# A change to a kernel

A Trainium2 kernel in Tile for eight cores. Each change is traced through the code before it is run; then its result is given, and at the end why.

## The inputs

From the reference program:

~~~python
D_MODEL = 2048
BATCH = 1
SEQ = 512
DEPTH = 1
GRID_W = 64
ROPE_THETA = 10000.0
Q_BLOCK = 128
EPS = 1e-6
HEAD_DIM = 128
HA = 8
HKV = 2
G_A = HA // HKV
HB = 8
QK_NOPE = 128
QK_ROPE = 64
V_DIM = 128
KV_RANK = 512
QK_B = QK_NOPE + QK_ROPE
W_QA = HA * HEAD_DIM
W_KA = HKV * HEAD_DIM
W_VA = HKV * HEAD_DIM
W_QB = HB * QK_B
W_CKV = KV_RANK
W_KPE = QK_ROPE
W_IN = W_QA + W_KA + W_VA + W_QB + W_CKV + W_KPE
MIX_A = HA * HEAD_DIM
MIX_B = HB * V_DIM
MIX_W = MIX_A + MIX_B
D_FF = 4 * D_MODEL
N_MOD = 6
kernel_name = "hybrid_gqa_mla_axialrope_block"
_drawn_inputs = setup_float32
def setup_float32(seed: int = 0) -> dict:
    key = jax.random.key(0)
    ks = jax.random.split(key, 20)
    f = jnp.float32
    def w(k, shape, fan_in):
        return jax.random.normal(k, shape, f) * (fan_in ** -0.5)
    def gain(k, shape):
        return 1.0 + 0.05 * jax.random.normal(k, shape, f)
    L = DEPTH
    return {
        "x": jax.random.normal(ks[0], (BATCH, SEQ, D_MODEL), f),
        "c": jax.random.normal(ks[1], (BATCH, D_MODEL), f),
        "w_ada": w(ks[2], (L, D_MODEL, N_MOD * D_MODEL), D_MODEL),
        "b_ada": 0.02 * jax.random.normal(ks[3], (L, N_MOD * D_MODEL), f),
        "g_pre_attn": gain(ks[4], (L, D_MODEL)),
        "w_in": w(ks[5], (L, D_MODEL, W_IN), D_MODEL),
        "g_q_a": gain(ks[6], (L, HEAD_DIM)),
        "g_k_a": gain(ks[7], (L, HEAD_DIM)),
        "g_ckv": gain(ks[8], (L, KV_RANK)),
        "w_kv_b": w(ks[9], (L, KV_RANK, HB * (QK_NOPE + V_DIM)), KV_RANK),
        "g_out_a": gain(ks[10], (L, MIX_A)),
        "g_out_b": gain(ks[11], (L, MIX_B)),
        "w_out": w(ks[12], (L, MIX_W, D_MODEL), MIX_W),
        "g_post_attn": gain(ks[13], (L, D_MODEL)),
        "g_pre_mlp": gain(ks[14], (L, D_MODEL)),
        "w_mlp_in": w(ks[15], (L, D_MODEL, D_FF), D_MODEL),
        "w_mlp_out": w(ks[16], (L, D_FF, D_MODEL), D_FF),
        "g_post_mlp": gain(ks[17], (L, D_MODEL)),
    }
def setup_float32(seed=0):
    import zlib
    import numpy as np
    out = dict(_drawn_inputs(seed))
    spreads = {}
    factors = {'g_pre_attn': 7.518,
     'g_q_a': 8.0,
     'g_k_a': 8.0,
     'g_ckv': 3.505,
     'g_out_a': 3.224,
     'g_out_b': 3.352}
    for name, (base, spread) in spreads.items():
        noise = np.random.default_rng([zlib.crc32(name.encode()), seed]).standard_normal(out[name].shape)
        drawn = base * np.exp(spread * noise) if base else spread * noise
        out[name] = __import__('jax').numpy.asarray(drawn.astype(out[name].dtype))
    for name, factor in factors.items():
        out[name] = (out[name] * factor).astype(out[name].dtype)
    return out
def setup_inputs():
    return {k: jnp.asarray(v).astype(jnp.bfloat16) for k, v in setup_float32(0).items()}
~~~

## The kernel

This version passes the check below. Parts that the changes do not touch are left out, as marked.

~~~python
import numpy as np
import ml_dtypes
import concourse.bass as bass
from concourse import mybir
BF = mybir.dt.bfloat16
F32 = mybir.dt.float32
ALU = mybir.AluOpType
ACT = mybir.ActivationFunctionType
AX = mybir.AxisListType
RG = [list(range(8))]
ALL = ("core_a", "core_b", "hbm")
EPS = 1e-6
def input_shard_spec():
    return {
        "w_kv_b": (None, None, ALL),
        "w_mlp_in": (None, None, ALL),
        "w_mlp_out": (None, ALL, None),
    }
def _rope_np(dim):
# ... lines 20 to 22 left out
    inv = np.float32(10000.0) ** (-np.arange(0, half, 2, dtype=np.float32) / np.float32(half))
    ar, ac = row[:, None] * inv, col[:, None] * inv
    ang = np.concatenate([ar, ar, ac, ac], axis=-1).astype(np.float32)
    def lay(a):
        return a.reshape(4, 128, dim).transpose(1, 0, 2).reshape(128, 4 * dim)
    return lay(np.cos(ang)).astype(np.float32), lay(np.sin(ang)).astype(np.float32)
def kernel(tc, ins, outs):
    nc = tc.nc
    V, S, G, T = nc.vector, nc.scalar, nc.gpsimd, nc.tensor
    out = outs[0]
    def gate(later, *earlier, sync=True):
        kind = mybir.DependencyClass.Sync if sync else mybir.DependencyClass.NoSync
        for e in earlier:
            tc.add_manual_dep(later.ins, e.ins.name, mybir.DependencyInfo(kind, mybir.DependencyReason.DATA), reason="pace")
    p = np.arange(128)
    ident = np.eye(128, dtype=np.float32)
    selY = np.zeros((128, 2, 32), np.float32)
    for t in range(2):
        for i in range(16):
            selY[np.arange(8) * 16 + i, t, t * 16 + i] = 1
    selB = np.zeros((128, 2, 128), np.float32)
    for r in range(2):
        for m in range(128):
            selB[2 * (m // 32) + r, r, m] = 1
    selX = np.zeros((8, 128, 2, 32), np.float32)
    for k in range(8):
        for t in range(2):
            for i in range(16):
                selX[k, 16 * k + i, t, 16 * t + i] = 1
    cb = np.concatenate([ident, selY.reshape(128, -1), selB.reshape(128, -1)], 1).astype(ml_dtypes.bfloat16)
    hh = (p[:, None] % 32 == p[None, :] % 32).astype(np.float32)
    cosA, sinA = _rope_np(128)
    cosB, sinB = _rope_np(64)
    cf = np.concatenate([np.full((128, 1), 1 / 16, np.float32), hh], 1).astype(np.float32)
    ctab = np.concatenate([cosA, sinA, cosB, sinB], 1).astype(np.float32)
    d_cb = nc.inline_tensor(cb, name="c_bf")
    d_cf = nc.inline_tensor(cf, name="c_f32")
    d_tab = nc.inline_tensor(ctab, name="c_tab")
    d_sx = nc.inline_tensor(selX.reshape(1024, 64).astype(ml_dtypes.bfloat16), name="c_selx")
    pid = nc.sync.partition_id()
    pidg = nc.gpsimd.partition_id()
    import contextlib
    es = contextlib.ExitStack()
    with es:
        sb = es.enter_context(tc.sbuf_pool(name="sb", bufs=1))
        ovp = es.enter_context(tc.sbuf_pool(name="ov", bufs=1))
        psp = es.enter_context(tc.psum_pool(name="ps", bufs=1))
        K = 1024
        def ov(shape, dt, name, kb):
            return ovp.tile(shape, dt, name=name, tag=name, offset=int(kb * K))
        def st(shape, dt=BF, name=None, tag=None, bufs=1):
            return sb.tile(shape, dt, name=name, tag=tag or name, bufs=bufs)
        def ps(name, shape, dt=F32, tag="acc"):
            return psp.tile(shape, dt, name=name, tag=tag, bufs={"acc": 4, "tp": 2, "sm": 2}[tag])
        def xchg(pairs, stream, **kw):
            with tc.collective(replica_groups=RG, shared_outs=[o[:] for o, _ in pairs], sems=len(pairs), stream=stream) as cc:
                incs = [cc.remote_dma_broadcast_einops(o[:], i, remote_sem=s, **kw) for (o, i), s in zip(pairs, cc.sems)]
                trig = list(cc.triggers)
                for (o, _), s, n in zip(pairs, cc.sems, incs):
# ... lines 82 to 87 stand in the diff
        consb = st([128, 448], BF, "consb")
        consf = st([128, 129], F32, "consf")
        wa = ins["w_ada"][0].rearrange("(p j) n -> p j n", j=16)
        ada1 = [ov([128, 4, 512], BF, f"ada1_{k}", 64 + 4 * k) for k in range(4)]
        bsl = st([128, 6], BF, "bsl")
        ba = ins["b_ada"][0]
        for k in range(4):
            DS(out=ada1[k][:, :, 0:256], in_=wa[:, 4 * k:4 * k + 4, bass.ds(pid * 256, 256)])
            DS(out=ada1[k][:, :, 256:512], in_=wa[:, 4 * k:4 * k + 4, bass.ds(pid * 256 + 2048, 256)])
            if k == 0:
                DS(out=consf[:, 0:1], in_=d_cf[:, 0:1])
                DS(out=bsl[:, 0:2], in_=ba[bass.ds(pid * 256, 256)].rearrange("(j p) -> p j", p=128))
                DS(out=bsl[:, 2:4], in_=ba[bass.ds(pid * 256 + 2048, 256)].rearrange("(j p) -> p j", p=128))
                DS(out=bsl[:, 4:6], in_=ins["g_pre_attn"][0, bass.ds(pid * 256, 256)].rearrange("(j p) -> p j", p=128))
                DS(out=consb[:, 0:128], in_=d_cb[:, 0:128])
        x = ov([128, 4, 2048], BF, "x", 0)
        xin = ins["x"][0].rearrange("(t p) d -> p t d", p=128)
        xl = [DS(out=x[:, t, :], in_=xin[:, t, :]) for t in range(4)]
        eps = st([128, 1], F32, "eps")
        V.memset(eps[:], EPS)
        ones = st([128, 128], BF, "ones")
        V.memset(ones[:], 1.0)
        identb = consb[:, 0:128]
        selYb = consb[:, 128:192].rearrange("p (t m) -> p t m", t=2)
        selBb = consb[0:8, 192:448].rearrange("p (r m) -> p r m", r=2)
        hhf = consf[:, 1:129]
        s16 = consf[:, 0:1]
        def rstd(o, ss, n, w):
            tmp = st([128, w], F32, "rstdtmp%d" % w, bufs=2)
            S.activation(tmp[:], ss, ACT.Ln, bias=eps[:, 0:1], scale=1.0 / n)
            S.activation(o, tmp[:], ACT.Exp, scale=-0.5)
        ca = st([128, 16], F32, "ca")
        ce = st([128, 16], F32, "ce")
        V.tensor_scalar(ce[:], ct[:], -1.0, 80.0, ALU.mult, ALU.min)
        S.activation(ce[:], ce[:], ACT.Exp)
        V.tensor_scalar(ce[:], ce[:], 1.0, None, ALU.add)
        V.reciprocal(ce[:], ce[:])
        V.tensor_tensor(ca[:], ce[:], ct[:], ALU.mult)
        chi = st([128, 16], BF, "chi")
        clo = st([128, 16], BF, "clo")
        V.tensor_copy(chi[:], ca[:])
        V.tensor_tensor(clo[:], ca[:], chi[:], ALU.subtract)
        crep = st([128, 16, 32], BF, "crep")
        V.tensor_copy(crep[:, :, 0:16], chi[:].unsqueeze(2).broadcast_to([128, 16, 16]))
        V.tensor_copy(crep[:, :, 16:32], clo[:].unsqueeze(2).broadcast_to([128, 16, 16]))
        def matvec(tiles, name):
            acc = ps("mv_" + name, [128, 512], tag="sm")
            for k in range(4):
                for q in range(4):
                    T.matmul(acc[32 * q:32 * q + 32, :], lhsT=crep[:, 4 * k + q, :], rhs=tiles[k][:, q, :],
                             start=(k == 0), stop=(k == 3))
# ... lines 139 to 145 stand in the diff
        modp = st([128, 4], F32, "modp")
        V.tensor_tensor(modp[:], mps[:], bsl[:, 0:4], ALU.add)
# ... lines 148 to 153 stand in the diff
        W = ov([128, 16, 520], BF, "W", 96)
        wi = ins["w_in"][0].rearrange("(c p) n -> p c n", p=128)
        for k in range(2):
            cs = slice(8 * k, 8 * k + 8)
            for d in (DS(out=W[:, cs, 0:64], in_=wi[:, cs, bass.ds(pid * 64 + 1024, 64)]),
# ... lines 159 to 205 stand in the diff
            T.matmul(bps[:], lhsT=shrep[c], rhs=W[:, c, 0:136], start=(c == 0), stop=(c == 15))
            for t in range(4):
                T.matmul(psS[t][:], lhsT=xT[:, c, 128 * t:128 * t + 128], rhs=W[:, c, 0:136], start=(c == 0), stop=(c == 15))
        bias = st([128, 456], F32, "bias")
        S.copy(bias[:, 0:136], bps[:])
# ... lines 211 to 229 stand in the diff
            if first is not None:
                gate(d, first)
            if len(big) >= 3:
                gate(d, big[-3])
            big.append(d)
# ... lines 235 to 240 stand in the diff
            for k in range(4):
                for mm in range(2):
                    off = 2048 * (2 + 2 * gcp + mm)
                    bulk(out=tiles[k][:, :, 256 * mm:256 * mm + 256], in_=wa[:, 4 * k:4 * k + 4, bass.ds(pid * 256 + off, 256)])
            ada2.append(tiles)
        brow = ov([1, 4, 256], BF, "brow", 155)
        grow = ov([1, 3, 256], BF, "grow", 157)
        for k, m in enumerate((2, 3, 4, 5)):
            gate(DS(out=brow[:, k, :], in_=ba[bass.ds(pid * 256 + 2048 * m, 256)].unsqueeze(0)), big[-4])
        for k, nm in enumerate(("g_post_attn", "g_pre_mlp", "g_post_mlp")):
            gate(DS(out=grow[:, k, :], in_=ins[nm][0, bass.ds(pid * 256, 256)].unsqueeze(0)), big[-4])
        gate(DS(out=consb[:, 128:448], in_=d_cb[:, 128:448]), big[-4])
# ... lines 253 to 261 stand in the diff
            bulk(out=W1[c // 4][:, 2 * (c % 4):2 * (c % 4) + 2, :], in_=w1in[:, 2 * c:2 * c + 2, :])
        W2 = [ov([128, 4, 2048], BF, f"W2_{k}", 16 * k) for k in range(2)]
        w2in = ins["w_mlp_out"][0].rearrange("(c p) n -> p c n", p=128)
# ... lines 265 to 279 stand in the diff
            E.tensor_tensor(a[:], src, ctab_, ALU.mult)
            E.tensor_tensor(b[:], src, stab_, ALU.mult)
            f = D // 4
            av = a[:].rearrange("p t (h w f) -> p (t h) w f", w=2, f=f)
            bv = b[:].rearrange("p t (h w f) -> p (t h) w f", w=2, f=f)
# ... lines 285 to 295 stand in the diff
        kpf = st([128, 4, 64], F32, "kpf")
# ... lines 297 to 302 stand in the diff
            S.activation(junk[:, 0:128], kaf[:, t, :], ACT.Square, accum_out=ssk[:, t:t + 1])
        rstd(rk[:], ssk[:], 128, 4)
        for t in range(4):
# ... lines 306 to 464 stand in the diff
            hs = st([128, 4, 128], BF, "h2s", bufs=2)
# ... lines 466 to 500 stand in the diff
            of = ov([128, 512], F32, f"of{hf}", 104 + 2 * hf)
            V.scalar_tensor_tensor(of[:], yps[:], ry[:, 0:1], grows[:, 3, :], ALU.mult, ALU.mult)
            ob = ov([128, 512], BF, f"ob{hf}", 108 + hf)
            V.tensor_tensor(ob[:], of[:], x1s[hf][:], ALU.add)
            og = ov([128, 8, 512], BF, f"og{hf}", (112.5, 134.5)[hf])
            xchg([(og, ob[:])], "o", repeat="R p f -> S p R f")
            for q in range(4):
                for tt in range(2):
                    r0 = 256 * hf + 128 * tt
# ... lines 510 to 524 stand in the diff
~~~

## The check

Each version is built for the chip and then run in the instruction-level simulator with its race detector on. The run must end, and the outputs must be finite and agree with the reference within bounds. A version can fail by a data race, a semaphore race, a deadlock, NaN or inf, wrong values, a read of memory that it has not written, or a refusal by the build. The simulator fills memory that was never written with NaN and refuses most reads of bytes that still belong to an earlier tile. Tile gives a tile its slot at its first write; tiles of one tag take their slots in the order in which the code first writes them, while other ready work may be reordered; a deadlock over slots is found when the kernel is built.

## Change 1, to the kernel above

~~~diff
--- before.py
+++ after.py
@@ -82,6 +82,8 @@
                     cc.wait_inc(s, n, acquire=[o[:]])
             return trig
         nc.scalar.preload_act_table_set("natural_log_exp_and_others")
+        ET = mybir.EngineType
+        es.enter_context(tc.manual_schedule(engines={ET.PE, ET.Activation, ET.DVE, ET.Pool}))
         DS = nc.sync.dma_start
         ct = st([128, 16], BF, "ct")
         DS(out=ct[:], in_=ins["c"][0, :].rearrange("(p j) -> p j", j=16))
@@ -139,7 +141,31 @@
             rows = st([128, 512], F32, "mvrows")
             V.tensor_copy(rows[:], acc[:])
             return rows
+        n_ev = [0]
+        def evac(o, i, scale=None, e=None):
+            n_ev[0] += 1
+            if e == "S" or (e is None and n_ev[0] % 2):
+                if scale is None:
+                    return S.copy(o, i)
+                return S.activation(o, i, ACT.Copy, scale=scale)
+            if scale is None:
+                return V.tensor_copy(o, i)
+            return V.tensor_scalar(o, i, scale, None, ALU.mult)
+        xT = ov([128, 16, 512], BF, "xT", 16)
+        ssx = st([128, 4], F32, "ssx")
+        rx = st([128, 4], F32, "rx")
+        junkx = ov([128, 2048], BF, "junkx", 32)
+        junk = st([128, 512], BF, "junk")
+        def xsq(t):
+            S.activation(junkx[:], x[:, t, :], ACT.Square, accum_out=ssx[:, t:t + 1])
+        def xtr(t, gs, e):
+            for g in gs:
+                tp = ps("xtp", [128, 4, 128], BF, tag="tp")
+                for c in range(4):
+                    T.transpose(tp[:, c, :], x[:, t, (4 * g + c) * 128:(4 * g + c + 1) * 128], identb)
+                evac(xT[:, 4 * g:4 * g + 4, 128 * t:128 * t + 128], tp[:], e=e[g % len(e)])
         rows = matvec(ada1, "a")
+        xsq(0)
         mps = ps("mps", [128, 4], tag="sm")
         for k in range(4):
             T.matmul(mps[:, k:k + 1], lhsT=rows[:, 128 * k:128 * k + 128], rhs=s16, start=True, stop=True)
@@ -148,6 +174,14 @@
         modw = V.scalar_tensor_tensor(modp[:, 2:4], modp[:, 2:4], 1.0, bsl[:, 4:6], ALU.add, ALU.mult)
         modall = st([128, 8, 4], F32, "modall")
         xchg([(modall, modp[:])], None, repeat="R p f -> S p R f")
+        xtr(0, range(4), "V")
+        xsq(1)
+        xtr(1, range(4), "V")
+        xtr(2, range(4), "SV")
+        xtr(3, range(4), "SV")
+        xsq(2)
+        xsq(3)
+        rstd(rx[:], ssx[:], 2048, 4)
         shbf = st([128, 16], BF, "shbf")
         V.tensor_copy(shbf[:].rearrange("p (r j) -> p r j", j=2), modall[:, :, 0:2])
         shrep = [shbf[:, c:c + 1].broadcast_to([128, 128]) for c in range(16)]
@@ -159,47 +193,24 @@
                       DS(out=W[:, cs, 64:128], in_=wi[:, cs, bass.ds(pid * 64 + 3072, 64)]),
                       DS(out=W[:, cs, 128:136], in_=wi[:, cs, bass.ds(pid * 8 + 3584, 8)])):
                 gate(d, modw)
+        DS(out=W[:, :, 136:264], in_=wi[:, :, bass.ds(pid * 128, 128)])
+        gqk = st([128, 2, 128], BF, "gqk")
+        DS(out=gqk[:, 0, :], in_=ins["g_q_a"][0, :].partition_broadcast(128))
+        DS(out=gqk[:, 1, :], in_=ins["g_k_a"][0, :].partition_broadcast(128))
+        tab = ov([128, 1536], F32, "tab", 112.5)
+        DS(out=tab[:], in_=d_tab[:, :])
         DS(out=W[:, :, 264:520], in_=wi[:, :, bass.ds(pid * 192 + 1536, 256)])
-        lastw = DS(out=W[:, :, 136:264], in_=wi[:, :, bass.ds(pid * 128, 128)])
         gcol = st([128, 2], BF, "gcol")
         DS(out=gcol[:, 0:1], in_=ins["g_out_a"][0, bass.ds(pid * 128, 128)].unsqueeze(1))
         DS(out=gcol[:, 1:2], in_=ins["g_out_b"][0, bass.ds(pid * 128, 128)].unsqueeze(1))
         gckv = st([128, 4], BF, "gckv")
         DS(out=gckv[:], in_=ins["g_ckv"][0].rearrange("(j p) -> p j", p=128))
-        gqk = st([128, 2, 128], BF, "gqk")
-        DS(out=gqk[:, 0, :], in_=ins["g_q_a"][0, :].partition_broadcast(128))
-        DS(out=gqk[:, 1, :], in_=ins["g_k_a"][0, :].partition_broadcast(128))
         gcolf = st([128, 2], F32, "gcolf")
+        gckvf = st([128, 4], F32, "gckvf")
+        for c in range(16):
+            (V if c % 4 != 3 else G).tensor_scalar(xT[:, c, :], xT[:, c, :], modall[:, c // 2, 2 + c % 2:3 + c % 2], None, ALU.mult)
         G.tensor_copy(gcolf[:], gcol[:])
-        gckvf = st([128, 4], F32, "gckvf")
         G.tensor_copy(gckvf[:], gckv[:])
-        tab = ov([128, 1536], F32, "tab", 112.5)
-        ltab = DS(out=tab[:], in_=d_tab[:, :])
-        xT = ov([128, 16, 512], BF, "xT", 16)
-        ssx = st([128, 4], F32, "ssx")
-        rx = st([128, 4], F32, "rx")
-        junkx = ov([128, 2048], BF, "junkx", 32)
-        junk = st([128, 512], BF, "junk")
-        n_ev = [0]
-        def evac(o, i, scale=None):
-            n_ev[0] += 1
-            if n_ev[0] % 2:
-                if scale is None:
-                    return S.copy(o, i)
-                return S.activation(o, i, ACT.Copy, scale=scale)
-            if scale is None:
-                return V.tensor_copy(o, i)
-            return V.tensor_scalar(o, i, scale, None, ALU.mult)
-        for t in range(4):
-            S.activation(junkx[:], x[:, t, :], ACT.Square, accum_out=ssx[:, t:t + 1])
-            for g in range(4):
-                tp = ps("xtp", [128, 4, 128], BF, tag="tp")
-                for c in range(4):
-                    T.transpose(tp[:, c, :], x[:, t, (4 * g + c) * 128:(4 * g + c + 1) * 128], identb)
-                V.tensor_copy(xT[:, 4 * g:4 * g + 4, 128 * t:128 * t + 128], tp[:])
-        rstd(rx[:], ssx[:], 2048, 4)
-        for c in range(16):
-            V.tensor_scalar(xT[:, c, :], xT[:, c, :], modall[:, c // 2, 2 + c % 2:3 + c % 2], None, ALU.mult)
         psS = [ps(f"psS{t}", [128, 136]) for t in range(4)]
         bps = ps("bps", [128, 136], tag="sm")
         for c in range(16):
@@ -211,19 +222,28 @@
         kvs = st([128, 4, 136], BF, "kvs")
         for t in range(4):
             kvw = V.scalar_tensor_tensor(kvs[:, t, :], psS[t][:], rx[:, t:t + 1], bias[:, 0:136], ALU.mult, ALU.add)
+        t_cA = tab[:, 0:512].rearrange("p (t d) -> p t d", t=4)
+        t_sA = tab[:, 512:1024].rearrange("p (t d) -> p t d", t=4)
+        t_cB = tab[:, 1024:1280].rearrange("p (t d) -> p t d", t=4)
+        t_sB = tab[:, 1280:1536].rearrange("p (t d) -> p t d", t=4)
+        gtab = [ov([128, 4, 128], F32, f"gtab{k}", 118.5 + 2 * k) for k in range(4)]
         kvg = ov([128, 8, 4, 136], BF, "kvg", 134.5)
         xchg([(kvg, kvs[:])], None, repeat="R p t f -> S p R t f")
-        bpq = ps("bpq", [128, 320], tag="sm")
-        for c in range(16):
-            T.matmul(bpq[:], lhsT=shrep[c], rhs=W[:, c, 136:456], start=(c == 0), stop=(c == 15))
-        S.copy(bias[:, 136:456], bpq[:])
-        psQ = [ps(f"psQ{t}", [128, 320]) for t in range(4)]
-        for c in range(16):
-            for t in range(4):
-                T.matmul(psQ[t][:], lhsT=xT[:, c, 128 * t:128 * t + 128], rhs=W[:, c, 136:456], start=(c == 0), stop=(c == 15))
-        qf = ov([128, 4, 320], F32, "qf", 144)
-        for t in range(4):
-            V.scalar_tensor_tensor(qf[:, t, :], psQ[t][:], rx[:, t:t + 1], bias[:, 136:456], ALU.mult, ALU.add)
+        for k in range(2):
+            gb = gqk[:, k, :].unsqueeze(1).broadcast_to([128, 4, 128])
+            G.tensor_tensor(gtab[2 * k][:], t_cA, gb, ALU.mult)
+            G.tensor_tensor(gtab[2 * k + 1][:], t_sA, gb, ALU.mult)
+        def proj(c0, c1, nm):
+            bp = ps("b" + nm, [128, c1 - c0], tag="sm")
+            for c in range(16):
+                T.matmul(bp[:], lhsT=shrep[c], rhs=W[:, c, c0:c1], start=(c == 0), stop=(c == 15))
+            S.copy(bias[:, c0:c1], bp[:])
+            def run(t):
+                acc = ps("p" + nm, [128, c1 - c0])
+                for c in range(16):
+                    T.matmul(acc[:], lhsT=xT[:, c, 128 * t:128 * t + 128], rhs=W[:, c, c0:c1], start=(c == 0), stop=(c == 15))
+                return acc
+            return run
         big = []
         def bulk(first=None, **kw):
             d = DS(**kw)
@@ -235,6 +255,9 @@
             return d
         wkv = st([128, 4, 256], BF, "wkv")
         bulk(first=kvw, out=wkv[:], in_=ins["w_kv_b"][0].rearrange("(c p) n -> p c n", p=128))
+        wo = ov([128, 2, 2048], BF, "wo", 126.5)
+        for h in range(2):
+            bulk(out=wo[:, h, :], in_=ins["w_out"][0, bass.ds(pid * 128 + 1024 * h, 128), :])
         ada2 = []
         for gcp in range(2):
             tiles = [ov([128, 4, 512], BF, f"ada2_{gcp}_{k}", 64 + 16 * gcp + 4 * k) for k in range(4)]
@@ -253,9 +276,6 @@
         gate(DS(out=consf[:, 1:129], in_=d_cf[:, 1:129]), big[-4])
         selX_ = st([128, 2, 32], BF, "selX")
         gate(DS(out=selX_[:].rearrange("p a b -> p (a b)"), in_=d_sx[bass.ds(pid * 128, 128), :]), big[-4])
-        wo = ov([128, 2, 2048], BF, "wo", 126.5)
-        for h in range(2):
-            bulk(out=wo[:, h, :], in_=ins["w_out"][0, bass.ds(pid * 128 + 1024 * h, 128), :])
         W1 = [ov([128, 8, 1024], BF, "W1a", 32), ov([128, 8, 1024], BF, "W1b", 48)]
         w1in = ins["w_mlp_in"][0].rearrange("(c p) n -> p c n", p=128)
         for c in range(8):
@@ -265,15 +285,6 @@
         for k in range(2):
             for m in range(4):
                 bulk(out=W2[k][:, m, :], in_=w2in[:, 4 * k + m, :])
-        t_cA = tab[:, 0:512].rearrange("p (t d) -> p t d", t=4)
-        t_sA = tab[:, 512:1024].rearrange("p (t d) -> p t d", t=4)
-        t_cB = tab[:, 1024:1280].rearrange("p (t d) -> p t d", t=4)
-        t_sB = tab[:, 1280:1536].rearrange("p (t d) -> p t d", t=4)
-        gtab = [ov([128, 4, 128], F32, f"gtab{k}", 118.5 + 2 * k) for k in range(4)]
-        for k in (1, 0):
-            gb = gqk[:, k, :].unsqueeze(1).broadcast_to([128, 4, 128])
-            G.tensor_tensor(gtab[2 * k][:], t_cA, gb, ALU.mult)
-            G.tensor_tensor(gtab[2 * k + 1][:], t_sA, gb, ALU.mult)
         def rope(o, src, ctab_, stab_, D, E, nm):
             a = st([128, 4, D], F32, "ropeA%d" % D, bufs=1)
             b = st([128, 4, D], F32, "ropeB%d" % D, bufs=1)
@@ -285,11 +296,27 @@
             oview = o.rearrange("p t (h w f) -> p (t h) w f", w=2, f=f)
             E.tensor_tensor(oview[:, :, 0, :], av[:, :, 0, :], bv[:, :, 1, :], ALU.subtract)
             E.tensor_tensor(oview[:, :, 1, :], av[:, :, 1, :], bv[:, :, 0, :], ALU.add)
-        def tpose4(dst, src, D):
+        def tpose4(dst, src, D, e):
             tp = ps("tp4", [128, 512], BF, tag="tp")
             for t in range(4):
                 T.transpose(tp[0:D, 128 * t:128 * t + 128], src(t), identb)
-            evac(dst, tp[0:D, :])
+            evac(dst, tp[0:D, :], e=e)
+        qaf = ov([128, 4, 128], F32, "qaf", 144)
+        qproj = proj(136, 264, "qa")
+        for t in range(4):
+            acc = qproj(t)
+            V.scalar_tensor_tensor(qaf[:, t, :], acc[:], rx[:, t:t + 1], bias[:, 136:264], ALU.mult, ALU.add)
+        ssq = st([128, 4], F32, "ssq")
+        rq = st([128, 4], F32, "rq")
+        for t in range(4):
+            S.activation(junk[:, 0:128], qaf[:, t, :], ACT.Square, accum_out=ssq[:, t:t + 1])
+        rstd(rq[:], ssq[:], 128, 4)
+        scA = st([128, 4], F32, "scA")
+        nscA = st([128, 4], F32, "nscA")
+        S.activation(scA[:], rq[:], ACT.Copy, scale=128 ** -0.5)
+        S.activation(nscA[:], rq[:], ACT.Copy, scale=-(128 ** -0.5))
+        qar = st([128, 4, 128], BF, "qar")
+        rope(qar[:], qaf[:], gtab[0][:], gtab[1][:], 128, V, "qa")
         grp = (pidg // 4) * 2
         kaf = ov([128, 4, 128], F32, "kaf", 149)
         va = st([128, 4, 128], BF, "va")
@@ -297,6 +324,8 @@
         G.tensor_copy(kaf[:].rearrange("p t (r c) -> p r t c", r=2), kvg[:, bass.ds(grp, 2), :, 0:64])
         G.tensor_copy(kpf[:].rearrange("p t (r c) -> p r t c", r=8), kvg[:, :, :, 128:136])
         G.tensor_copy(va[:].rearrange("p t (r c) -> p r t c", r=2), kvg[:, bass.ds(grp + 4, 2), :, 0:64])
+        kpr = st([128, 4, 64], BF, "kpr")
+        rope(kpr[:], kpf[:], t_cB, t_sB, 64, G, "kp")
         ssk = st([128, 4], F32, "ssk")
         rk = st([128, 4], F32, "rk")
         for t in range(4):
@@ -306,159 +335,169 @@
             S.activation(kaf[:, t, :], kaf[:, t, :], ACT.Copy, scale=rk[:, t:t + 1])
         kar = st([128, 4, 128], BF, "kar")
         rope(kar[:], kaf[:], gtab[2][:], gtab[3][:], 128, V, "ka")
-        kaT = st([128, 512], BF, "kaT")
-        tpose4(kaT[:], lambda t: kar[:, t, :], 128)
-        ssc = st([128, 4], F32, "ssc")
-        rc = st([128, 4], F32, "rc")
-        for t in range(4):
-            S.activation(junk[:, 0:512].rearrange("p (r c) -> p r c", r=8), kvg[:, :, t, 64:128], ACT.Square, accum_out=ssc[:, t:t + 1])
-        rstd(rc[:], ssc[:], 512, 4)
+        qproj = proj(264, 456, "qb")
+        qaT = st([128, 512], BF, "qaT")
+        tpose4(qaT[:], lambda t: qar[:, t, :], 128, "V")
         ckT = ov([128, 4, 512], BF, "ckT", 151)
         for c in range(4):
             tp = ps("tpc", [128, 512], BF, tag="tp")
             for t in range(4):
                 for e in range(2):
                     T.transpose(tp[64 * e:64 * e + 64, 128 * t:128 * t + 128], kvg[:, 2 * c + e, t, 64:128], identb)
-            evac(ckT[:, c, :], tp[:], gckvf[:, c:c + 1])
+            evac(ckT[:, c, :], tp[:], gckvf[:, c:c + 1], e="S")
+        ssc = st([128, 4], F32, "ssc")
+        rc = st([128, 4], F32, "rc")
+        for t in range(4):
+            S.activation(junk[:, 0:512].rearrange("p (r c) -> p r c", r=8), kvg[:, :, t, 64:128], ACT.Square, accum_out=ssc[:, t:t + 1])
+        rstd(rc[:], ssc[:], 512, 4)
+        kaT = st([128, 512], BF, "kaT")
+        tpose4(kaT[:], lambda t: kar[:, t, :], 128, "V")
         kvb = st([128, 4, 256], BF, "kvb")
-        for t in range(4):
+        def kvmm(t, e):
             acc = ps("kvps", [128, 256])
             for c in range(4):
                 T.matmul(acc[:], lhsT=ckT[:, c, 128 * t:128 * t + 128], rhs=wkv[:, c, :], start=(c == 0), stop=(c == 3))
-            evac(kvb[:, t, :], acc[:], rc[:, t:t + 1])
-        kpr = st([128, 4, 64], BF, "kpr")
-        rope(kpr[:], kpf[:], t_cB, t_sB, 64, G, "kp")
+            evac(kvb[:, t, :], acc[:], rc[:, t:t + 1], e=e)
+        qn = st([128, 4, 128], BF, "qn")
+        qpf = ov([128, 4, 64], F32, "qpf", 146)
+        def qbp(t):
+            acc = qproj(t)
+            V.scalar_tensor_tensor(qn[:, t, :], acc[:, 0:128], rx[:, t:t + 1], bias[:, 264:392], ALU.mult, ALU.add)
+            V.scalar_tensor_tensor(qpf[:, t, :], acc[:, 128:192], rx[:, t:t + 1], bias[:, 392:456], ALU.mult, ALU.add)
         kpT = st([64, 512], BF, "kpT")
         knT = st([128, 512], BF, "knT")
-        tpose4(kpT[:], lambda t: kpr[:, t, :], 64)
-        tpose4(knT[:], lambda t: kvb[:, t, 0:128], 128)
-        ssq = st([128, 4], F32, "ssq")
-        rq = st([128, 4], F32, "rq")
-        for t in range(4):
-            S.activation(junk[:, 0:128], qf[:, t, 0:128], ACT.Square, accum_out=ssq[:, t:t + 1])
-        rstd(rq[:], ssq[:], 128, 4)
-        scA = st([128, 4], F32, "scA")
-        nscA = st([128, 4], F32, "nscA")
-        V.tensor_scalar(scA[:], rq[:], 128 ** -0.5, None, ALU.mult)
-        V.tensor_scalar(nscA[:], rq[:], -(128 ** -0.5), None, ALU.mult)
-        qar = st([128, 4, 128], BF, "qar")
-        rope(qar[:], qf[:, :, 0:128], gtab[0][:], gtab[1][:], 128, V, "qa")
-        qn = st([128, 4, 128], BF, "qn")
-        S.copy(qn[:], qf[:, :, 128:256])
-        qpr = st([128, 4, 64], BF, "qpr")
-        rope(qpr[:], qf[:, :, 256:320], t_cB, t_sB, 64, G, "qp")
-        qaT = st([128, 512], BF, "qaT")
         qnT = st([128, 512], BF, "qnT")
         qpT = st([64, 512], BF, "qpT")
-        tpose4(qaT[:], lambda t: qar[:, t, :], 128)
-        tpose4(qnT[:], lambda t: qn[:, t, :], 128)
-        tpose4(qpT[:], lambda t: qpr[:, t, :], 64)
+        qpr = st([128, 4, 64], BF, "qpr")
         mrow = ov([1, 4, 256], F32, "mrow", 108.25)
-        for gcp in range(2):
+        msend = ov([1, 4, 256], BF, "msend", 144)
+        mgat = ov([8, 1024], BF, "mgat", 149)
+        grows = ov([128, 4, 512], BF, "grows", 96)
+        xown = st([128, 2, 512], BF, "xown")
+        def gates_mv(gcp):
             rows = matvec(ada2[gcp], f"b{gcp}")
+            return rows
+        def gates_row(gcp, rows):
             rps = ps("rps", [1, 512], tag="sm")
             T.matmul(rps[:], lhsT=s16, rhs=rows[:], start=True, stop=True)
             V.tensor_tensor(mrow[:, 2 * gcp:2 * gcp + 2, :].rearrange("p a b -> p (a b)"), rps[:], brow[:, 2 * gcp:2 * gcp + 2, :].rearrange("p a b -> p (a b)"), ALU.add)
-        msend = ov([1, 4, 256], BF, "msend", 144)
-        V.tensor_tensor(msend[:, 0, :], mrow[:, 0, :], grow[:, 0, :], ALU.mult)
-        V.tensor_copy(msend[:, 1, :], mrow[:, 1, :])
-        V.scalar_tensor_tensor(msend[:, 2, :], mrow[:, 2, :], 1.0, grow[:, 1, :], ALU.add, ALU.mult)
-        V.tensor_tensor(msend[:, 3, :], mrow[:, 3, :], grow[:, 2, :], ALU.mult)
-        mgat = ov([8, 1024], BF, "mgat", 149)
-        xchg([(mgat, msend[:].rearrange("p a b -> p (a b)"))], None, repeat="R p f -> S (R p) f")
-        grows = ov([128, 4, 512], BF, "grows", 96)
-        for m in range(4):
+        def gates_send():
+            G.tensor_tensor(msend[:, 0, :], mrow[:, 0, :], grow[:, 0, :], ALU.mult)
+            G.tensor_copy(msend[:, 1, :], mrow[:, 1, :])
+            V.scalar_tensor_tensor(msend[:, 2, :], mrow[:, 2, :], 1.0, grow[:, 1, :], ALU.add, ALU.mult)
+            V.tensor_tensor(msend[:, 3, :], mrow[:, 3, :], grow[:, 2, :], ALU.mult)
+            xchg([(mgat, msend[:].rearrange("p a b -> p (a b)"))], None, repeat="R p f -> S (R p) f")
+        def gates_bc(m):
             gp = ps("gp", [128, 512], tag="sm")
             for q in range(2):
                 T.matmul(gp[:, 256 * q:256 * q + 256], lhsT=selBb[:, q, :], rhs=mgat[:, 256 * m:256 * m + 256], start=True, stop=True)
             evac(grows[:, m, :], gp[:])
-        xown = st([128, 2, 512], BF, "xown")
-        for hf in range(2):
+        def xownf(hf, e):
             gp = ps("xo", [128, 512], tag="sm")
-            for q in range(4):
-                for t in range(2):
+            for t in range(2):
+                for q in range(4):
                     T.matmul(gp[32 * q:32 * q + 32, :], lhsT=selX_[:, t, :], rhs=x[:, 2 * hf + t, 512 * q:512 * q + 512], start=(t == 0), stop=(t == 1))
-            evac(xown[:, hf, :], gp[:])
+            evac(xown[:, hf, :], gp[:], e=e)
         scB = 192 ** -0.5
         rls = st([128, 2, 4], F32, "rls")
-        def attend(h, hf):
-            PT = ov([128, 4, 256], BF, f"PT{h}{hf}", 100 + 2 * h)
-            for tt in range(2):
-                t = 2 * hf + tt
-                qs = slice(128 * t, 128 * t + 128)
-                s_ps = ps("s_ps", [128, 512])
-                if h == 0:
-                    T.matmul(s_ps[:], lhsT=qaT[:, qs], rhs=kaT[:], start=True, stop=True)
-                else:
-                    T.matmul(s_ps[:], lhsT=qnT[:, qs], rhs=knT[:], start=True, stop=False)
-                    T.matmul(s_ps[:], lhsT=qpT[:, qs], rhs=kpT[:], start=False, stop=True)
-                mx = st([128, 1], F32, "mx", bufs=4)
-                V.reduce_max(mx[:], s_ps[:], axis=AX.X)
-                nm = st([128, 1], F32, "nm", bufs=4)
-                V.tensor_scalar(nm[:], mx[:], nscA[:, t:t + 1] if h == 0 else -scB, None, ALU.mult)
-                P = st([128, 512], BF, "P", bufs=2)
-                ls = st([128, 1], F32, "ls", bufs=4)
-                S.activation(P[:], s_ps[:], ACT.Exp, bias=nm[:, 0:1], scale=scA[:, t:t + 1] if h == 0 else scB, accum_out=ls[:, 0:1])
-                V.reciprocal(rls[:, h, t:t + 1], ls[:])
-                tp = ps("tpp", [128, 4, 128], BF, tag="tp")
-                for c in range(4):
-                    T.transpose(tp[:, c, :], P[:, 128 * c:128 * c + 128], identb)
-                evac(PT[:, :, 128 * tt:128 * tt + 128], tp[:])
+        Ps, PTs, oTs, zrs = {}, {}, {}, {}
+        def score(u):
+            h, t = u // 4, u % 4
+            qs = slice(128 * t, 128 * t + 128)
+            s_ps = ps("s_ps", [128, 512])
+            if h == 0:
+                T.matmul(s_ps[:], lhsT=qaT[:, qs], rhs=kaT[:], start=True, stop=True)
+            else:
+                T.matmul(s_ps[:], lhsT=qnT[:, qs], rhs=knT[:], start=True, stop=False)
+                T.matmul(s_ps[:], lhsT=qpT[:, qs], rhs=kpT[:], start=False, stop=True)
+            mx = st([128, 1], F32, "mx", bufs=4)
+            V.reduce_max(mx[:], s_ps[:], axis=AX.X)
+            nm = st([128, 1], F32, "nm", bufs=4)
+            V.tensor_scalar(nm[:], mx[:], nscA[:, t:t + 1] if h == 0 else -scB, None, ALU.mult)
+            P = st([128, 512], BF, "P", bufs=3)
+            ls = st([128, 1], F32, "ls", bufs=8)
+            S.activation(P[:], s_ps[:], ACT.Exp, bias=nm[:, 0:1], scale=scA[:, t:t + 1] if h == 0 else scB, accum_out=ls[:, 0:1])
+            Ps[u] = (P, ls)
+        def trans(u, e):
+            h, t = u // 4, u % 4
+            P, ls = Ps[u]
+            if t % 2 == 0:
+                PTs[u // 2] = ov([128, 4, 256], BF, f"PT{u // 2}", 100 + 2 * (u // 2 % 2))
+            tp = ps("tpp", [128, 4, 128], BF, tag="tp")
+            for c in range(4):
+                T.transpose(tp[:, c, :], P[:, 128 * c:128 * c + 128], identb)
+            evac(PTs[u // 2][:, :, 128 * (t % 2):128 * (t % 2) + 128], tp[:], e=e)
+            V.reciprocal(rls[:, h, t:t + 1], ls[:])
+        def pv(g):
+            h = g // 2
             o_ps = ps("o_ps", [128, 256])
             for c in range(4):
-                T.matmul(o_ps[:], lhsT=va[:, c, :] if h == 0 else kvb[:, c, 128:256], rhs=PT[:, c, :], start=(c == 0), stop=(c == 3))
+                T.matmul(o_ps[:], lhsT=va[:, c, :] if h == 0 else kvb[:, c, 128:256], rhs=PTs[g][:, c, :], start=(c == 0), stop=(c == 3))
             oT = st([128, 256], BF, "oT", bufs=2)
             sq = st([128, 256], BF, "sq", bufs=2)
             V.tensor_scalar(oT[:], o_ps[:], gcolf[:, h:h + 1], None, ALU.mult)
             S.activation(sq[:], o_ps[:], ACT.Square)
-            zs = [ov([128, 2050], BF, f"zs{h}{hf}{tt}", 64 + 4.125 * (2 * h + tt)) for tt in range(2)]
-            zr = [ov([128, 2050], BF, f"zr{h}{hf}{tt}", 80.5 + 4.125 * (2 * h + tt) if h * 2 + tt < 3 else 104) for tt in range(2)]
-            for tt in range(2):
-                r = rls[:, h, 2 * hf + tt:2 * hf + tt + 1]
-                sp = ps("ssp", [128, 1], tag="tp")
-                T.matmul(sp[:], lhsT=sq[:, 128 * tt:128 * tt + 128], rhs=ones[:, 0:1], start=True, stop=True)
-                V.tensor_scalar(zs[tt][:, 2048:2049], sp[:], r, r, ALU.mult, ALU.mult)
-                V.tensor_copy(zs[tt][:, 2049:2050], ones[:, 0:1])
-                for n in range(4):
-                    acc = ps("zacc", [128, 512])
-                    T.matmul(acc[:], lhsT=oT[:, 128 * tt:128 * tt + 128], rhs=wo[:, h, 512 * n:512 * n + 512], start=True, stop=True)
-                    evac(zs[tt][:, 512 * n:512 * n + 512], acc[:], r)
+            zs = [ov([128, 2050], BF, f"zs{g}{tt}", (0, 0, 8.125, 80.5)[g] + 4.0625 * tt) for tt in range(2)]
+            oTs[g] = (oT, sq, zs)
+        def zproj(g, tt):
+            h = g // 2
+            oT, sq, zs = oTs[g]
+            t = 2 * (g % 2) + tt
+            r = rls[:, h, t:t + 1]
+            sp = ps("ssp", [128, 1], tag="tp")
+            T.matmul(sp[:], lhsT=sq[:, 128 * tt:128 * tt + 128], rhs=ones[:, 0:1], start=True, stop=True)
+            V.tensor_scalar(zs[tt][:, 2048:2049], sp[:], r, r, ALU.mult, ALU.mult)
+            V.tensor_copy(zs[tt][:, 2049:2050], ones[:, 0:1])
+            for n in range(4):
+                acc = ps("zacc", [128, 512])
+                T.matmul(acc[:], lhsT=oT[:, 128 * tt:128 * tt + 128], rhs=wo[:, h, 512 * n:512 * n + 512], start=True, stop=True)
+                evac(zs[tt][:, 512 * n:512 * n + 512], acc[:], r)
+        ZR = [[16.25, 20.375, 24.5, 104], [64, 68.125, 72.25, 76.375]]
+        def zsend(g):
+            h, hf = g // 2, g % 2
+            zs = oTs[g][2]
+            zr = [ov([128, 2050], BF, f"zr{g}{tt}", ZR[hf][2 * h + tt]) for tt in range(2)]
             xchg([(zr[tt], zs[tt][:]) for tt in range(2)], "z", rearrange="R (S i) c -> S (R i) c")
-            return zr
+            zrs[g] = zr
         def row_rstd(src, o, nm):
             ss = st([128, 1], F32, "rr", bufs=2)
             S.activation(junk[:], src, ACT.Square, accum_out=ss[:])
             hp = ps("hp", [128, 1], tag="tp")
             T.matmul(hp[:], lhsT=hhf, rhs=ss[:], start=True, stop=True)
             rstd(o, hp[:], 2048, 1)
-        x1s, h2g = [], []
-        def post(hf, zrs):
+        x1s, h2g = {}, {}
+        def post(hf):
             ssz = ps("ssz", [128, 2], tag="tp")
             psz = []
             for h in range(2):
+                zr = zrs[2 * h + hf]
                 pz = ps(f"pz{h}", [128, 512], tag="sm")
                 for tt in range(2):
                     for q in range(4):
-                        T.matmul(pz[32 * q:32 * q + 32, :], lhsT=selYb[:, tt, :], rhs=zrs[h][tt][:, 512 * q:512 * q + 512], start=(tt == 0), stop=(tt == 1))
+                        T.matmul(pz[32 * q:32 * q + 32, :], lhsT=selYb[:, tt, :], rhs=zr[tt][:, 512 * q:512 * q + 512], start=(tt == 0), stop=(tt == 1))
                 for tt in range(2):
                     for q in range(4):
-                        T.matmul(ssz[32 * q:32 * q + 32, h:h + 1], lhsT=selYb[:, tt, :], rhs=zrs[h][tt][:, 2048:2049], start=(tt == 0), stop=(tt == 1))
+                        T.matmul(ssz[32 * q:32 * q + 32, h:h + 1], lhsT=selYb[:, tt, :], rhs=zr[tt][:, 2048:2049], start=(tt == 0), stop=(tt == 1))
                 psz.append(pz)
             rab = st([128, 2], F32, "rab", bufs=2)
             rstd(rab[:], ssz[:], 1024, 2)
             zt = ov([128, 512], F32, f"zt{hf}", 154.5)
             S.activation(zt[:], psz[0][:], ACT.Copy, scale=rab[:, 0:1])
             V.scalar_tensor_tensor(zt[:], psz[1][:], rab[:, 1:2], zt[:], ALU.mult, ALU.add)
+            yield
             rz = st([128, 1], F32, "rz", bufs=2)
             row_rstd(zt[:], rz[:], "z")
             x1 = st([128, 512], F32, f"x1_{hf}")
             V.scalar_tensor_tensor(x1[:], zt[:], rz[:, 0:1], grows[:, 0, :], ALU.mult, ALU.mult)
             V.tensor_tensor(x1[:], x1[:], xown[:, hf, :], ALU.add)
+            x1s[hf] = x1
+            yield
             r2 = st([128, 1], F32, "r2", bufs=2)
             row_rstd(x1[:], r2[:], "x")
             h2 = st([128, 512], BF, "h2", bufs=1)
             V.scalar_tensor_tensor(h2[:], x1[:], r2[:, 0:1], grows[:, 2, :], ALU.mult, ALU.mult)
             V.tensor_tensor(h2[:], h2[:], grows[:, 1, :], ALU.add)
+            yield
             tp = ps("h2tp", [128, 4, 128], BF, tag="tp")
             for j in range(4):
                 T.transpose(tp[:, j, :], h2[:, 128 * j:128 * j + 128], identb)
@@ -466,35 +505,35 @@
             S.copy(hs[:], tp[:])
             hg = ov([128, 8, 4, 128], BF, f"h2g{hf}", (112.5, 134.5)[hf])
             xchg([(hg, hs[:])], "h", repeat="R p j f -> S p R j f")
-            x1s.append(x1)
-            h2g.append(hg)
+            h2g[hf] = hg
         uT = ov([128, 8, 512], BF, "uT", 142.5)
-        def mlp1(hf):
-            for m in range(8):
-                acc = ps("uacc", [128, 256])
-                for q in range(4):
-                    for j in range(4):
-                        kc = 4 * q + j
-                        T.matmul(acc[:].rearrange("p (r f) -> p r f", r=8), lhsT=W1[kc // 8][:, kc % 8, 128 * m:128 * m + 128],
-                                 rhs=h2g[hf][:, :, j, 32 * q:32 * q + 32], start=(kc == 0), stop=(kc == 15))
-                ur = st([128, 256], BF, "ur", bufs=2)
-                S.activation(ur[:].rearrange("p (t r i) -> p r t i", t=2, r=8), acc[:].rearrange("p (r t i) -> p r t i", r=8, t=2), ACT.Relu)
-                V.tensor_tensor(uT[:, m, 256 * hf:256 * hf + 256], ur[:], ur[:], ALU.mult)
-        def mlp2(hf):
-            yps = ps("Y", [128, 512], tag="sm")
-            for n in range(4):
-                ys = ov([128, 2, 512], BF, f"ys{hf}{n}", 64 + 2 * n + 8 * hf)
-                yr = ov([128, 2, 512], BF, f"yr{hf}{n}", 80 + 2 * n + 8 * hf)
-                for tt in range(2):
-                    t = 2 * hf + tt
-                    acc = ps("yacc", [128, 512])
-                    for m in range(8):
-                        T.matmul(acc[:], lhsT=uT[:, m, 128 * t:128 * t + 128], rhs=W2[m // 4][:, m % 4, 512 * n:512 * n + 512], start=(m == 0), stop=(m == 7))
-                    evac(ys[:, tt, :], acc[:])
-                xchg([(yr, ys[:])], "y", rearrange="R (S i) t c -> S (R i) t c")
-                for tt in range(2):
-                    T.matmul(yps[32 * n:32 * n + 32, :], lhsT=selYb[:, tt, :], rhs=yr[:, tt, :], start=(tt == 0), stop=(tt == 1))
-            return yps
+        def mlp1(hf, m):
+            acc = ps("uacc", [128, 256])
+            for q in range(4):
+                for j in range(4):
+                    kc = 4 * q + j
+                    T.matmul(acc[:].rearrange("p (r f) -> p r f", r=8), lhsT=W1[kc // 8][:, kc % 8, 128 * m:128 * m + 128],
+                             rhs=h2g[hf][:, :, j, 32 * q:32 * q + 32], start=(kc == 0), stop=(kc == 15))
+            ur = st([128, 256], BF, "ur", bufs=2)
+            S.activation(ur[:].rearrange("p (t r i) -> p r t i", t=2, r=8), acc[:].rearrange("p (r t i) -> p r t i", r=8, t=2), ACT.Relu)
+            V.tensor_tensor(uT[:, m, 256 * hf:256 * hf + 256], ur[:], ur[:], ALU.mult)
+        yrs, ypss = {}, {}
+        def mlp2(hf, n):
+            ys = ov([128, 2, 512], BF, f"ys{hf}{n}", 64 + 2 * n + 8 * hf)
+            yr = ov([128, 2, 512], BF, f"yr{hf}{n}", 80 + 2 * n + 8 * hf)
+            for tt in range(2):
+                t = 2 * hf + tt
+                acc = ps("yacc", [128, 512])
+                for m in range(8):
+                    T.matmul(acc[:], lhsT=uT[:, m, 128 * t:128 * t + 128], rhs=W2[m // 4][:, m % 4, 512 * n:512 * n + 512], start=(m == 0), stop=(m == 7))
+                evac(ys[:, tt, :], acc[:])
+            xchg([(yr, ys[:])], "y", rearrange="R (S i) t c -> S (R i) t c")
+            yrs[hf, n] = yr
+        def ysum(hf, n):
+            if hf not in ypss:
+                ypss[hf] = ps(f"Y{hf}", [128, 512], tag="sm")
+            for tt in range(2):
+                T.matmul(ypss[hf][32 * n:32 * n + 32, :], lhsT=selYb[:, tt, :], rhs=yrs[hf, n][:, tt, :], start=(tt == 0), stop=(tt == 1))
         def final(hf, yps):
             ry = st([128, 1], F32, "ry", bufs=2)
             row_rstd(yps[:], ry[:], "y")
@@ -510,15 +549,83 @@
                     eng = (nc.sync, nc.scalar)[tt] if hf else nc.sync
                     eng.dma_start(out=out[0, r0:r0 + 128, 512 * q:512 * q + 512].rearrange("(r i) c -> i r c", i=16),
                                   in_=og[32 * q + 16 * tt:32 * q + 16 * tt + 16, :, :])
-        zA = attend(0, 0)
-        zB = attend(1, 0)
-        post(0, [zA, zB])
-        zA = attend(0, 1)
-        zB = attend(1, 1)
-        post(1, [zA, zB])
-        mlp1(0)
-        mlp1(1)
-        y0 = mlp2(0)
-        y1 = mlp2(1)
-        final(0, y0)
-        final(1, y1)
+        score(0)
+        qbp(0)
+        score(1)
+        kvmm(0, "S")
+        trans(0, "V")
+        qbp(1)
+        kvmm(1, "S")
+        score(2)
+        trans(1, "V")
+        qbp(2)
+        pv(0)
+        score(3)
+        kvmm(2, "S")
+        trans(2, "V")
+        qbp(3)
+        rope(qpr[:], qpf[:], t_cB, t_sB, 64, G, "qp")
+        kvmm(3, "S")
+        trans(3, "V")
+        tpose4(kpT[:], lambda t: kpr[:, t, :], 64, "S")
+        tpose4(knT[:], lambda t: kvb[:, t, 0:128], 128, "V")
+        tpose4(qnT[:], lambda t: qn[:, t, :], 128, "S")
+        zproj(0, 0)
+        tpose4(qpT[:], lambda t: qpr[:, t, :], 64, "V")
+        zproj(0, 1)
+        zsend(0)
+        score(4)
+        pv(1)
+        score(5)
+        trans(4, "S")
+        rows = gates_mv(0)
+        score(6)
+        trans(5, "S")
+        pv(2)
+        gates_row(0, rows)
+        score(7)
+        zproj(2, 0)
+        trans(6, "V")
+        zproj(2, 1)
+        zsend(2)
+        trans(7, "S")
+        zproj(1, 0)
+        rows = gates_mv(1)
+        zproj(1, 1)
+        zsend(1)
+        pv(3)
+        gates_row(1, rows)
+        zproj(3, 0)
+        gates_send()
+        zproj(3, 1)
+        zsend(3)
+        xownf(0, "V")
+        xownf(1, "S")
+        for m in range(4):
+            gates_bc(m)
+        for _ in post(0):
+            pass
+        p1 = post(1)
+        next(p1)
+        for m in range(8):
+            mlp1(0, m)
+            if 1 <= m <= 3:
+                next(p1, None)
+        for m in range(8):
+            mlp1(1, m)
+        mlp2(0, 0)
+        mlp2(0, 1)
+        for n in range(2, 4):
+            mlp2(0, n)
+            ysum(0, n - 2)
+        mlp2(1, 0)
+        ysum(0, 2)
+        mlp2(1, 1)
+        ysum(0, 3)
+        final(0, ypss[0])
+        for n in range(2, 4):
+            mlp2(1, n)
+            ysum(1, n - 2)
+        ysum(1, 2)
+        ysum(1, 3)
+        final(1, ypss[1])
~~~

### Trace

1. Hunks in order.
 - 82: `tc.manual_schedule` over PE, Activation, DVE, Pool; SP stays outside.
 - 139–174: `evac` gains `e`; `xT` (16–32 KiB) and `junkx` (32–36) move earlier; `xsq`/`xtr` (tag "tp") run around the first exchange.
 - 159–211: W, gqk and tab loads reordered; the xT scaling is split between DVE and Pool.
 - 211–285: gtab moved up, `proj` replaces psQ/qf, `wo` loaded earlier.
 - 285–306: qaf (144–146) and its rope; the kp rope moves up.
 - 306–466: attention becomes `score`/`trans`/`pv`/`zproj`/`zsend`; zs, zr and PT offsets change; xown becomes `xownf`; `post` becomes a generator.
 - 466–510: per-m `mlp1`, per-n `mlp2`, `ysum`.
 - 510: the explicit call order.

2. Early part. Does any first read precede its write? `xtr` reads x and identb, both loaded above it. `evac` takes tp into xT. The scaling reads modall after the exchange in code, and xT after `xtr`. Pool gets SBUF operands only (xT, modall), which suits an engine without PSUM access. `evac(..., e="V")` skips the parity branch. `rx` is written by `rstd` before kvs reads it. These reads all have earlier writers.

3. `proj`. `bp` is [128,128], then [128,192], in "sm"; both fit a 2 KiB bank. `run(t)` takes one "acc" tile, and the next DVE operation consumes it. c0..c1 is 136–264, then 264–456, both inside W's 520 columns. In bias, column 264 starts the nope part and 392 the rope part; `qbp` splits acc at 128, which matches. The widths agree.

4. Attention slots. P has bufs=3: score 0, 1, trans 0, score 2, trans 1, score 3, trans 2. At score(3) P0 has been read by trans(0), so its slot is free. Later, score 4, 5, trans 4, score 6, trans 5, score 7 never needs more than three. PT2 takes 100 KiB after `pv(0)`; PT3 takes 102 at trans(6), after `pv(1)`. oT has bufs=2: `pv(2)` needs g0's slot, last read in `zproj(0,1)`, earlier; `pv(3)` needs that of g1 or g2, last read in `zproj(1,1)` and `zproj(2,1)`, both earlier. These rings turn in code order.

5. PSUM tags. 4 + 2 + 2 gives eight banks. In `post`, ssz holds one "tp" and is read by `rstd` before hp; pz0 and pz1 take both "sm" slots and are consumed before the first yield. `ypss[0]` and `ypss[1]` can hold both "sm" slots; nothing else in "sm" follows them. Nothing sticks here.

6. Fixed offsets of zs. `(0, 0, 8.125, 80.5)[g] + 4.0625 * tt`; each tile is 2050 × 2 = 4100 bytes.
 - g=0: bytes 0–4100 and 4160–8260.
 - g=1: the same places.
 - g=2: bytes 8320–12420 and 12480–16580.
 - g=3: from 80.5 KiB.

 Who owns bytes 0–16384 before that? `x = ov([128, 4, 2048], BF, "x", 0)`, 16384 bytes per partition. The first write to a zs tile in `zproj(0, 0)` is `V.tensor_scalar(zs[tt][:, 2048:2049], sp[:], r, r, ...)`, at bytes 4096–4098 of zs00, inside x's second row block.

7. Is x dead by then? The old code read x in the xown loop, which preceded `attend`. Now `xownf` does it: `rhs=x[:, 2 * hf + t, 512 * q:512 * q + 512]`, and its calls stand after `zsend(3)`. So x has accessors later in code than all of `zproj(0..3)`. A tile's release depends on all of its accessors, so x is released only after the matmuls of `xownf(1)`. That zs00 waits for this release, rather than writing over x, agrees with the older layout: W2_0 also sits at 0, its DMA code precedes the xown reads, and that version gives right values.

8. Can `xownf` run ahead of zs00's first write? Its matmuls need only selX, x and an "sm" slot in its turn, so a free scheduler might hoist them. But PE and DVE are now under `manual_schedule`, which by its name keeps code order. The DVE operation writing zs00 waits for x. Following it on DVE is the evacuation in `tpose4(qpT[:], ..., 64, "V")`. In PE order, `score(4)` has `T.matmul(s_ps[:], lhsT=qpT[:, qs], ...)`, which needs that evacuation. `xownf(0)` on PE comes after `score(4)`. The chain is:
 - the zs00 write waits for the release of x;
 - that release waits for `xownf` on PE;
 - `xownf` stands on PE behind `score(4)`, which needs qpT;
 - qpT waits on DVE behind the zs00 write.

 It closes on itself. The zacc banks add another stop: S evacuations into zs00 wait for the same bytes, so "acc" also fills.

9. Could W2 loosen it? W2_0 at 0–16 KiB and W2_1 at 16–32 KiB are loaded from SP, which is outside the manual order. W2_0 needs x released as well, so it cannot go first. W2_1 waits for xT, last read by `qbp(3)`. zr00 at 16.25 KiB and zr01 at 20.375 want the same bytes, and so does zs21, whose end at 16580 passes 16384. If W2_1 were placed first it would be held until `mlp2`, which depends on zr: a second possible cycle. It depends on how the load chain is paced, so it ranks below step 8.

10. Remaining offsets. mrow at 108.25 clears zr21, which ends near 108.004. msend over qaf and mgat over kaf come after the last reads of those. zs3 at 80.5 and zr1 at 64 follow `gates_mv(1)` and `gates_mv(0)`. uT over kvg's tail, msend and mgat comes after them. These lie in order.

11. Weighing. The cycle through x needs no particular timing: zs00 cannot take bytes 0–4100 until `xownf` has read x, and code order puts `xownf` behind work that needs DVE past that write. The W2_1 contention is only possible. One reservation is that the exact strictness of `manual_schedule` is inferred from its name; a looser order could let `xownf` go first. The forecast is a slot deadlock, most likely found at build.

Verdict before the run: it deadlocks (chance of passing: 7 in 100).

### Result

The version deadlocked.

~~~text
concourse.bass_interp.DeadlockException: Deadlock detected!
Tile PT0_788 (needed by I-794, InstTensorCopy from kernel.py::152) is waiting for a slot of tag 'PT0' (without tag= or offset=, a tile's tag is its name) of pool 'ov' (bufs=1); live tiles on the bytes of that tag's free slots: W_298.
Tile W2_0_494 (needed by I-496, InstDMACopy from kernel.py::249) is waiting for a slot of tag 'W2_0' (without tag= or offset=, a tile's tag is its name) of pool 'ov' (bufs=1); live tiles on the bytes of that tag's free slots: x_132.
If tiles on the same bytes must be live at the same time, give one of them other bytes, for example with offset= or a larger ring window.
Core 0, ins I-499, InstDMACopy from kernel.py::249 deadlocked waiting for instruction I-496, InstDMACopy from kernel.py::249 to complete in instruction I-499
Core 0, ins I-500, InstDMACopy from kernel.py::249 deadlocked waiting for instruction I-497, InstDMACopy from kernel.py::249 to complete in instruction I-500
Core 0, ins I-795, InstReciprocal from kernel.py::430 deadlocked waiting for instruction I-794, InstTensorCopy from kernel.py::152 to start in instruction I-795
Core 0, ins I-813, InstTensorScalarPtr from kernel.py::365 deadlocked waiting for instruction I-795, InstReciprocal from kernel.py::430 to start in instruction I-813
Core 0, ins I-814, InstTensorScalarPtr from kernel.py::366 deadlocked waiting for instruction I-813, InstTensorScalarPtr from kernel.py::365 to start in instruction I-814
Core 0, ins I-824, InstTensorReduce from kernel.py::414 deadlocked waiting for instruction I-814, InstTensorScalarPtr from kernel.py::366 to start in instruction I-824
Core 0, ins I-826, InstTensorScalarPtr from kernel.py::416 deadlocked waiting for instruction 
~~~

## Trying a fix

`I-794` (152) is `trans(0)`'s DVE evacuation; `PT0` (102400–104448) lies inside `W` (98304–114944). DVE stops there: `I-795` (430), then `qbp(1)`'s 365 and 366. `W` is read through `qbp(3)`, but PE meets `pv(0)`, which needs PT0, first. The changed call order beside offset 100 closes this cycle; PT1 repeats it. `I-496` (249) shows `W2_0` waiting for `x`, as steps 7 and 8 concern. Overlapping first writes keep program order, so zs0 also waits for W2_0, and zr0 for W2_1, until `mlp2`. The message is cut after 416. PT needs bytes free before `score`: gtab2 and gtab3, dead after the `ka` rope, are exactly 4 KiB. `xownf` must precede zs0, and W2's loads must follow the zs and zr tiles.

~~~diff
--- before.py
+++ after.py
@@ -283,7 +283,4 @@
         W2 = [ov([128, 4, 2048], BF, f"W2_{k}", 16 * k) for k in range(2)]
         w2in = ins["w_mlp_out"][0].rearrange("(c p) n -> p c n", p=128)
-        for k in range(2):
-            for m in range(4):
-                bulk(out=W2[k][:, m, :], in_=w2in[:, 4 * k + m, :])
         def rope(o, src, ctab_, stab_, D, E, nm):
             a = st([128, 4, D], F32, "ropeA%d" % D, bufs=1)
@@ -423,5 +420,5 @@
             P, ls = Ps[u]
             if t % 2 == 0:
-                PTs[u // 2] = ov([128, 4, 256], BF, f"PT{u // 2}", 100 + 2 * (u // 2 % 2))
+                PTs[u // 2] = ov([128, 4, 256], BF, f"PT{u // 2}", 122.5 + 2 * (u // 2 % 2))
             tp = ps("tpp", [128, 4, 128], BF, tag="tp")
             for c in range(4):
@@ -571,4 +568,6 @@
         tpose4(knT[:], lambda t: kvb[:, t, 0:128], 128, "V")
         tpose4(qnT[:], lambda t: qn[:, t, :], 128, "S")
+        xownf(0, "V")
+        xownf(1, "S")
         zproj(0, 0)
         tpose4(qpT[:], lambda t: qpr[:, t, :], 64, "V")
@@ -600,10 +599,11 @@
         zproj(3, 1)
         zsend(3)
-        xownf(0, "V")
-        xownf(1, "S")
         for m in range(4):
             gates_bc(m)
         for _ in post(0):
             pass
+        for k in range(2):
+            for m in range(4):
+                bulk(out=W2[k][:, m, :], in_=w2in[:, 4 * k + m, :])
         p1 = post(1)
         next(p1)
~~~

PT0 and PT1 now wait only for the finished `ka` rope and end at 126.5 KiB, where `wo` begins. `x` is last read before zs0, and W2 follows zs0 to zs2 and the zr reads of `post(0)`, still ahead of `mlp2`. No space is added, and the PSUM rings turn in code order. The risk is a left-out line, the pacing of `selX_`, or a collective's ordering that the first deadlock hid. Chance of passing: 77 in 100.

The patched version passed the check.

The pass confirms the patch as a whole; no hunk was run alone, nor the version on a chip. It removes the reported cycle of PT0 and W. The entry of `W2_0` against `x` can be a consequence of that stop, since `xownf` stands behind `pv(0)` on PE; the other three hunks remove the overlaps in use of zs with x and of zs and zr with W2 that the code shows. "PT1 repeats it" is false: `qbp(3)`'s matmuls precede `pv(1)` and need no PT1. Of zs and zr, only zs0 to zs2, zr0 and zr20 share bytes with W2. It gives up the late `xownf` and the early place of W2's loads.

## Why change 1 failed

What decides is that a tile's first write waits until the tiles written earlier in code on its bytes have had their last use, while PE and DVE keep code order. The first half shows in the message's slot entries. For DVE the second half shows in the chain it lists; for PE it follows from its place in the same `manual_schedule` call.

Before the change all psQ matmuls preceded `attend`, so W was dead when PT was written. The xown reads preceded it too, and zs and zr lay above 64 KiB, away from x and W2.

On a chip. The build stops while the instructions are being ordered, so no program exists and nothing reaches a chip.

The trace in hindsight. The forecast of a deadlock was right, but by a wrong cause: steps 6 to 8 blame zs00 against x, while the message names PT0 against W, met before any `zproj`. Step 4 is false where it closes, "These rings turn in code order": its count for PT leaves out W on the same bytes. Its P and oT counts recompute correctly.

The zs00 chain recomputes too: bytes 4096–4098 lie in x, and `xownf` stands after `score(4)`. It would probably have been a later deadlock; no run tested it alone, and the patched version does not have it. Step 9's remark that W2_0 needs x released is confirmed by the message. But its "so it cannot go first" is false, and its ranking of the W2 contention as only possible, which step 11 repeats, is too weak: the first writes to W2 stand earlier in code than those to zs and zr, so they come first on the shared bytes however the loads are paced. Step 8 inferred `manual_schedule` from its name; the DVE chain fits that.

To carry over. When work is reordered under a manual engine order and tiles sit at fixed offsets, list for each tile the older tiles on its bytes, DMA-loaded ones included, and check that their last use does not have to wait, through engine order, data or slots, for the new tile's first write, starting with the earliest call. Outside a `tc.block()`, `If`, loop or `tile_critical` section, a last use that stands earlier in code than that write is safe; a later one, as `qbp(3)` is for PT1, must be traced.
